# A change to a kernel

A Trainium2 kernel in Tile. Each change is traced through the code before it is run; then its result is given, and at the end why.

## The inputs

From the reference program:

~~~python
D_MODEL = 1024
BATCH = 1
SEQ = 256
DEPTH = 2
HEAD_DIM = 64
ATTN_WIDTH = D_MODEL // 2
ATTN_HEADS = ATTN_WIDTH // HEAD_DIM
KV_HEADS = 2
GROUP = ATTN_HEADS // KV_HEADS
IDX_HEADS = 16
IDX_DIM = 64
INDEX_TOPK = 256
Q_BLOCK = 128
CONV_WIDTH = D_MODEL // 4
CONV_KERNEL = 31
POOL_WIDTH = D_MODEL // 4
POOL_GROUPS = 4
POOL_GROUP_DIM = POOL_WIDTH // POOL_GROUPS
POOL_WINDOWS = (2, 4, 8, 16)
POOL_PAD = max(POOL_WINDOWS)
MIX_WIDTH = ATTN_WIDTH + CONV_WIDTH + POOL_WIDTH
D_FF = 4 * D_MODEL
PLE_DIM = 256
ROPE_THETA = 500000.0
ROPE_DIM = HEAD_DIM // 4
MAX_POS_OFFSET = 1024
NORM_EPS = 1e-6
LN_EPS = 1e-5
IN_SIZES = (
    ATTN_WIDTH,
    KV_HEADS * HEAD_DIM,
    KV_HEADS * HEAD_DIM,
    IDX_HEADS * IDX_DIM,
    IDX_DIM,
    IDX_HEADS,
    2 * CONV_WIDTH,
    POOL_WIDTH,
)
IN_WIDTH = int(sum(IN_SIZES))
IN_SPLITS = [int(v) for v in np.cumsum(IN_SIZES)[:-1]]
CHUNK = 64
EPS = 1e-6
LRU_WIDTH = D_MODEL
LRU_BLOCKS = 16
LRU_CONV = 4
LRU_C = 8.0
def setup_inputs(seed=0):
    out = dict(first_inputs(seed))
    for name, value in second_inputs(seed + 1).items():
        if name != "x":
            out[name + "_2"] = value
    return out
def setup_inputs(seed=0):
    import zlib
    import numpy as np
    out = dict(_drawn_inputs(seed))
    spreads = {}
    factors = {'conv_ln_b': 3.102,
     'ffn1_pre_g_2': 5.729,
     'ffn1_post_g_2': 8.0,
     'mix_pre_g_2': 2.745,
     'lru_conv_b_2': 5.661,
     'lru_b_a_2': 64.0,
     'lru_b_x_2': 64.0,
     'mix_post_g_2': 5.007,
     'ffn2_pre_g_2': 7.332,
     'ffn2_post_g_2': 26.484}
    for name, (base, spread) in spreads.items():
        noise = np.random.default_rng([zlib.crc32(name.encode()), seed]).standard_normal(out[name].shape)
        drawn = base * np.exp(spread * noise) if base else spread * noise
        out[name] = __import__('jax').numpy.asarray(drawn.astype(out[name].dtype))
    for name, factor in factors.items():
        out[name] = (out[name] * factor).astype(out[name].dtype)
    return out
~~~

## The kernel

This version passes the check below. Parts that the changes do not touch are left out, as marked.

~~~python
from contextlib import ExitStack
import numpy as np
import concourse.bass as bass
import concourse.tile as tile
from concourse import mybir
from concourse.masks import make_identity
from concourse._compat import with_exitstack
F32 = mybir.dt.float32
F32R = mybir.dt.float32r
BF16 = mybir.dt.bfloat16
I32 = mybir.dt.int32
AF = mybir.ActivationFunctionType
ALU = mybir.AluOpType
AX = mybir.AxisListType
P = 128
D = 1024
SEQ = 256
KD = D // P
LAG = 4
SLOTS = 8
RAW = 4
MID = 20
SMALL = 6
MP = 3
POOL_TAPS = 24
NEG = -1.0e30
GONE = -3.0e38
EPS = 1e-6
LN_EPS = 1e-5
WINDOWS = (2, 4, 8, 16)
CONV_K = 31
HIST = CONV_K - 1
DFF2 = 2816
GELU_C = 0.7978845608028654
MIX = {"xa": 0, "ya": 1024, "q": 2048, "k": 3072, "v": 4096, "g": 6144,
       "sb": 8192, "sc": 9216, "sh": 10240, "ga": 11264, "gb": 12288, "gc": 13312}
class Net:
    def __init__(self, ctx, tc, io, out):
        self.tc, self.nc, self.io, self.out = tc, tc.nc, io, out
        pool = lambda name, bufs, **k: ctx.enter_context(tc.tile_pool(name=name, bufs=bufs, **k))
# ... lines 41 to 45 left out
        self.ps = pool("ps", 2, space=bass.MemoryType.PSUM)
        self.cache = {}
        self.pos = [0, 0]
        self.who = 0
        self.last = [None, None]
        self.shared = {}
    def tile(self, shape, tag, dtype=F32, bufs=2, pool=None):
        return (pool or self.wk).tile(shape, dtype, tag=tag, name=tag, bufs=bufs)
    def mid(self, *shape):
        n = int(np.prod(shape))
        o = self.wk.tile([P, 528], F32, tag="mid", name="mid", bufs=MID)[:, :n]
        return o if len(shape) == 1 else self.shaped(o, shape)
    def small(self, *shape):
        n = int(np.prod(shape))
        o = self.wk.tile([P, 320], F32, tag="small", name="small", bufs=SMALL)[:, :n]
        return o if len(shape) == 1 else self.shaped(o, shape)
    @staticmethod
    def shaped(o, shape):
        names = "abcd"[:len(shape)]
        return o.rearrange("p (%s) -> p %s" % (" ".join(names), " ".join(names)), **dict(zip(names, shape)))
    def bank(self, tag):
        return self.ps.tile([P, 512], F32, tag=tag, name=tag, bufs={"mm": 2, "tr": 2, "acc": 4}[tag])
    def weights(self, t, load):
        i = self.pos[t]
        self.pos[t] += 1
        if t == 1:
            return self.cache.pop(i)
        nc = self.nc
        raw = self.raw_p.tile([P, 2, 512], F32, tag="raw", name="raw", bufs=RAW)
        hi = self.w_p.tile([P, 2, 512], F32R, tag="whi", name="whi", bufs=SLOTS)
        lo = self.w_p.tile([P, 2, 512], F32R, tag="wlo", name="wlo", bufs=SLOTS)
        width = load(raw)
        src = raw[:, :, :width]
        nc.scalar.activation(hi[:, :, :width], src, AF.Copy)
        nc.vector.tensor_sub(lo[:, :, :width], src, hi[:, :, :width].bitcast(F32))
        self.cache[i] = hi, lo
        return hi, lo
    def mm3(self, ps, lhs, k, rhs, j, width, start, stop):
        nc = self.nc
        xh, xl = lhs
        wh, wl = rhs
        o = ps[:, :width]
        nc.tensor.matmul(o, xh[:, k, :], wh[:, j, :width], start=start, stop=False)
        nc.tensor.matmul(o, xh[:, k, :], wl[:, j, :width], start=False, stop=False)
        self.last[self.who] = nc.tensor.matmul(o, xl[:, k, :], wh[:, j, :width], start=False, stop=stop)
    def cols(self, t, lhs, w, pieces, ps, ks=range(KD), first=True, last=True):
        ks = list(ks)
        width = sum(n for _, n in pieces)
        for c in range(0, len(ks), 2):
            k0 = ks[c]
            def load(raw):
                at = 0
                for c0, n in pieces:
                    src = w[k0 * P:(k0 + 2) * P, c0:c0 + n].rearrange("(k p) c -> p k c", p=P)
                    self.nc.sync.dma_start(raw[:, :, at:at + n], src)
                    at += n
                return width
            rhs = self.weights(t, load)
            for j in range(2):
                self.mm3(ps, lhs, k0 + j, rhs, j, width,
                         first and c + j == 0, last and c + j == len(ks) - 1)
            yield
    def rows(self, t, lhs, w, row0, nk, accs, first, last):
        for c in range(nk):
            def load(raw):
                self.nc.sync.dma_start(raw.rearrange("p h c -> p (h c)"),
                                       w[row0 + c * P:row0 + (c + 1) * P, :])
                return 512
            rhs = self.weights(t, load)
            for j in range(2):
                self.mm3(accs[j], lhs, c, rhs, j, 512, first and c == 0, last and c == nk - 1)
            yield
    def transpose(self, ps, j, src):
        self.nc.tensor.transpose(ps[:, j * P:(j + 1) * P], src, self.ident)
    def split(self, dst, k0, n, src):
        hi, lo = (d[:, k0:k0 + n, :] for d in dst)
        src = src.rearrange("p (k c) -> p k c", k=n)
        self.nc.scalar.activation(hi, src, AF.Copy)
        self.nc.vector.tensor_sub(lo, src, hi.bitcast(F32))
    def pair(self, n, tag, bufs):
        return (self.x_p.tile([P, n, P], F32R, tag=tag + "h", name=tag + "h", bufs=bufs),
                self.x_p.tile([P, n, P], F32R, tag=tag + "l", name=tag + "l", bufs=bufs))
    def turn(self, dst, k0, n, src):
        ps = self.bank("tr")
        for j in range(n):
            self.transpose(ps, j, src[:, j * P:(j + 1) * P])
        self.split(dst, k0, n, ps[:, :n * P])
    def turn_scaled(self, src, vec, c0):
        nc = self.nc
        dst = self.pair(KD, "x", 4)
        for half in range(2):
            ps = self.bank("tr")
            for j in range(4):
                self.transpose(ps, j, src[:, (4 * half + j) * P:(4 * half + j + 1) * P])
            for j in range(4):
                k = 4 * half + j
                s = ps[:, j * P:(j + 1) * P]
                g = vec[:, c0 + k:c0 + k + 1]
                self.last_act = nc.scalar.activation(dst[0][:, k, :], s, AF.Copy, scale=g)
                nc.vector.scalar_tensor_tensor(dst[1][:, k, :], s, g, dst[0][:, k, :].bitcast(F32),
                                               op0=ALU.mult, op1=ALU.subtract)
        return dst
    def rsqrt(self, sums, n, eps, half=False):
        g = self.nc.gpsimd
        m = sums[0].shape[-1]
        v = self.tile([P, 4], "rs_v", bufs=4)[:, :m]
        o = self.tile([P, 4], "rs_o", bufs=6)[:, :m]
        f = 4.0 if half else 1.0
        src = sums[0]
        if len(sums) == 2:
            g.tensor_add(v, sums[0], sums[1])
            src = v
        g.tensor_scalar(v, src, f / n, f * eps, op0=ALU.mult, op1=ALU.add)
        g.tensor_tensor(o, v, self.power[:, :m], op=ALU.pow)
        return o
    def sumsq(self, srcs):
        nc = self.nc
        ss = self.tile([P, 4], "ss", bufs=4)
        for j, src in enumerate(srcs):
            junk = self.tile([P, 1024], "junk", BF16, bufs=1)
            nc.scalar.activation(junk[:, :src.shape[-1]], src, AF.Square, accum_out=ss[:, j:j + 1])
        return [ss[:, j:j + 1] for j in range(len(srcs))]
    def scaled(self, src, f, tag):
        o = self.tile([P, 1], tag, bufs=4)
        self.nc.vector.tensor_scalar(o, src, f, None, op0=ALU.mult)
        return o
    def pre_norm(self, t, vec, c0):
        h = self.h[t]
        x = self.turn_scaled(h, vec, c0)
        with self.tc.issue_after(self.last_act.ins):
            ss = self.sumsq([h])
        return x, self.rsqrt(ss, D, EPS)
    def add_normed(self, t, accs, gain, half):
        nc, h = self.nc, self.h[t]
        r = self.rsqrt(self.sumsq(accs), D, EPS, half)
        tmp = [self.mid(512) for _ in range(2)]
        for j in range(2):
            nc.vector.tensor_mul(tmp[j], accs[j], gain[j])
        for j in range(2):
            c = slice(512 * j, 512 * j + 512)
            nc.vector.scalar_tensor_tensor(h[:, c], tmp[j], r, h[:, c], op0=ALU.mult, op1=ALU.add)
    def share(self, t, key, make):
        if t == 0:
            self.shared[key] = make()
        return self.shared[key]
    def gain(self, t, key, src):
        def make():
            halves = [self.mid(512) for _ in range(2)]
            for j, g in enumerate(halves):
                self.nc.sync.dma_start(g, src[512 * j:512 * j + 512].partition_broadcast(P))
            return halves
        return self.share(t, key, make)
    def setup(self):
        nc, io, cp = self.nc, self.io, self.cp
        self.h = [cp.tile([P, D], F32, tag="h%d" % t, name="h%d" % t) for t in range(2)]
        a = cp.tile([P, 86], F32, tag="v10", name="v1")
# ... lines 202 to 204 left out
        self.ident = cp.tile([P, P], F32, tag="ident", name="ident")
        make_identity(nc, self.ident)
        self.poolw = cp.tile([P, 2, P], F32, tag="poolw", name="poolw")
        nc.gpsimd.memset(self.poolw, 0.0)
        self.power = cp.tile([P, 4], F32, tag="power", name="power")
        nc.gpsimd.memset(self.power, -0.5)
        self.v1, self.v2 = [a], []
        for l in range(2):
            if l:
                a = cp.tile([P, 86], F32, tag="v11", name="v1")
                nc.scalar.dma_start(a, io["vec1"][1])
                self.v1.append(a)
            b = cp.tile([P, 112], F32, tag="v2%d" % l, name="v2")
            nc.scalar.dma_start(b, io["vec2"][l])
            self.v2.append(b)
    def setup_next(self):
        nc, io, cp = self.nc, self.io, self.cp
        self.rope1 = [self.rope_table(io["positions"][t], io["freq"][0:8], 8, "ra%d" % t) for t in range(2)]
        self.rope2 = [self.rope_table(io["positions_2"][t], io["freq"][8:136], P, "rb%d" % t) for t in range(2)]
        self.causal = cp.tile([P, SEQ], F32, tag="causal", name="causal")
# ... lines 225 to 227 left out
        self.cnt = cp.tile([P, 2, 16], F32, tag="cnt", name="cnt")
        nc.scalar.dma_start(self.cnt, io["pool_count"])
        self.decay = cp.tile([P, 4, 2, P], F32, tag="decay", name="decay")
        nc.scalar.dma_start(self.decay, io["decay"])
        self.hln = []
        for l in range(2):
            w = cp.tile([P, 4], F32, tag="hln%d" % l, name="hln")
            nc.vector.tensor_scalar(w, self.v1[l][:, 18:22], 0.5, None, op0=ALU.mult)
            self.hln.append(w)
    def setup_late(self):
        nc, cp = self.nc, self.cp
        self.lam = []
        for l in range(2):
            w = cp.tile([P, KD], F32, tag="lam%d" % l, name="lam")
# ... lines 242 to 247 left out
            nc.scalar.activation(e, e, AF.Exp)
            nc.vector.tensor_scalar(q, e, 1.0, None, op0=ALU.add)
            nc.scalar.activation(w, q, AF.Ln)
            d = self.small(KD)
            nc.vector.tensor_scalar(d, q, -1.0, None, op0=ALU.add)
            nc.vector.tensor_sub(d, e, d)
            nc.vector.reciprocal(q, q)
            nc.vector.tensor_mul(d, d, q)
            nc.vector.tensor_add(w, w, d)
            nc.vector.tensor_scalar(m, m, 0.0, None, op0=ALU.max)
            nc.vector.tensor_add(w, w, m)
            nc.vector.tensor_scalar(w, w, -2.0, None, op0=ALU.mult)
            self.lam.append(w)
        self.hb = []
        for l in range(2):
            w = cp.tile([P, 16], F32, tag="hb%d" % l, name="hb")
            nc.vector.tensor_scalar(w, self.v2[l][:, 64:80], 0.5, None, op0=ALU.mult)
            self.hb.append(w)
    def rope_table(self, pos, freq, n, tag):
        nc, cp = self.nc, self.cp
        pi_i = self.tile([P, 1], "rp_i", I32, bufs=2)
        nc.scalar.dma_start(pi_i, pos)
        pf = self.tile([P, 1], "rp_f", bufs=2)
# ... lines 271 to 273 left out
        nc.scalar.dma_start(a, freq.partition_broadcast(P))
        nc.vector.tensor_scalar(a, a, pf, None, op0=ALU.mult)
        nc.vector.tensor_scalar(k, a, float(1.0 / (2.0 * np.pi)), 12582912.0, op0=ALU.mult, op1=ALU.add)
        nc.vector.tensor_scalar(k, k, -12582912.0, None, op0=ALU.add)
        c1 = 6.28125
        c2 = float(np.float32(np.round((2.0 * np.pi - c1) * 2.0 ** 20) / 2.0 ** 20))
# ... lines 280 to 284 left out
        cos = cp.tile([P, 2, n], F32, tag=tag + "c", name=tag + "c")
        sin = cp.tile([P, 2, n], F32, tag=tag + "s", name=tag + "s")
        nc.scalar.activation(sin[:, 1, :], a, AF.Sin)
        nc.vector.tensor_scalar(sin[:, 0, :], sin[:, 1, :], -1.0, None, op0=ALU.mult)
        nc.vector.tensor_scalar(k, a, -1.0, None, op0=ALU.mult)
        nc.vector.tensor_tensor(a, a, k, op=ALU.max)
        nc.vector.tensor_scalar(a, a, -1.0, float(np.pi / 2), op0=ALU.mult, op1=ALU.add)
# ... lines 292 to 294 left out
    def turned(self, a, b, x, table, n):
        v = self.nc.vector
        cos, sin = table
        m = cos.shape[-1]
        v.tensor_mul(a, x, cos[:, None, :, :].to_broadcast([P, n, 2, m]))
        for i in range(2):
            v.tensor_mul(b[:, :, i, :], x[:, :, 1 - i, :], sin[:, None, i, :].to_broadcast([P, n, m]))
    def block1(self, t, l):
        nc, io = self.nc, self.io
        vec = self.v1[l]
        w_in = io["w_in"][l]
        kT = self.share(t, ("kT", l), lambda: self.tile([P, SEQ], "kT", bufs=1))
        kiT = self.share(t, ("kiT", l), lambda: self.tile([P, SEQ], "kiT", bufs=1))
        vv = self.share(t, ("v", l), lambda: self.tile([P, 2, P], "vv", bufs=1))
        mine = slice(t * P, (t + 1) * P)
        x, r = self.pre_norm(t, vec, 0)
        hr = self.scaled(r, 0.5, "hr")
        qT = self.mid(4, P)
        qiT = [self.mid(4, P) for _ in range(2)]
        y = self.pair(KD, "x", 4)
        self.local_start(t, l)
        ps = self.bank("mm")
        yield from self.cols(t, x, w_in, [(2384, 256)], ps)
        a = self.small(256)
        nc.scalar.activation(a, ps[:, :256], AF.Copy, scale=r)
        self.local_fill(t, self.pool_in, 16, a)
        ps = self.bank("mm")
        yield from self.cols(t, x, w_in, [(1872, 512)], ps)
        a = self.small(256)
        th = self.small(256)
        nc.scalar.activation(a, ps[:, :256], AF.Copy, scale=hr)
        nc.scalar.activation(th, ps[:, 256:], AF.Tanh, scale=hr)
        nc.vector.scalar_tensor_tensor(a, th, 1.0, a, op0=ALU.add, op1=ALU.mult)
        self.local_fill(t, self.conv_in, HIST, a)
        if t == 1:
            self.pool_all()
            self.conv_all(l)
        S = (t + 1) * P
        idx = self.small(SEQ)[:, :S]
        ps = self.bank("mm")
        yield from self.cols(t, x, w_in, [(1536, 336)], ps)
        u = self.mid(512)
        wi = self.tile([P, 16], "wi", bufs=2)
        nc.scalar.activation(u[:, :320], ps[:, :320], AF.Copy, scale=r)
        nc.scalar.activation(wi, ps[:, 320:336], AF.Copy, scale=r)
        self.rotate(t, u[:, 0:320], 5)
        nc.vector.tensor_copy(u[:, 384:448], u[:, 256:320])
        nc.vector.tensor_copy(u[:, 448:512], u[:, 256:320])
        tr = self.bank("tr")
        for j, c in enumerate((384, 0, 128)):
            self.transpose(tr, j, u[:, c:c + P])
        nc.vector.tensor_copy(kiT[:, mine], tr[:, :P])
        nc.scalar.copy(qiT[1][:, 2:4, :].rearrange("p a b -> p (a b)"), tr[:, P:3 * P])
        self.score_index(t, 3, wi, qiT, kiT, idx, True)
        ps = self.bank("mm")
        yield from self.cols(t, x, w_in, [(640, 128), (512, 128), (768, 256)], ps)
        u = self.mid(512)
        nc.scalar.activation(u[:, 128:], ps[:, 128:], AF.Copy, scale=r)
        nc.scalar.activation(vv[:, t, :], ps[:, :128], AF.Copy, scale=r)
        self.rotate(t, u[:, 128:512], 6)
        tr = self.bank("tr")
        for j, c in enumerate((256, 384, 128)):
            self.transpose(tr, j, u[:, c:c + P])
        nc.scalar.copy(qiT[0][:, 0:2, :].rearrange("p a b -> p (a b)"), tr[:, :2 * P])
        nc.vector.tensor_copy(kT[:, mine], tr[:, 2 * P:3 * P])
        self.score_index(t, 0, wi, qiT, kiT, idx, False)
        ps = self.bank("mm")
        yield from self.cols(t, x, w_in, [(1024, 512)], ps)
        u = self.mid(512)
        nc.scalar.activation(u, ps, AF.Copy, scale=r)
        self.rotate(t, u, 8)
        tr = self.bank("tr")
        for j in range(4):
            self.transpose(tr, j, u[:, j * P:(j + 1) * P])
        for b in range(2):
            nc.scalar.copy(qiT[b][:, 2 - 2 * b:4 - 2 * b, :].rearrange("p a b -> p (a b)"),
                           tr[:, 2 * b * P:2 * (b + 1) * P])
        self.score_index(t, 1, wi, qiT, kiT, idx, False)
        self.score_index(t, 2, wi, qiT, kiT, idx, False)
        self.select(t, idx)
        self.pool_finish(t, l, y)
        self.conv_finish(t, l, y)
        ps = self.bank("mm")
        yield from self.cols(t, x, w_in, [(0, 512)], ps)
        u = self.mid(512)
        nc.scalar.activation(u.rearrange("p (g k d) -> p k g d", g=4, k=2),
                             ps.rearrange("p (k g d) -> p k g d", g=4, k=2), AF.Copy, scale=r)
        self.rotate(t, u, 8)
        tr = self.bank("tr")
        for j in range(4):
            self.transpose(tr, j, u[:, j * P:(j + 1) * P])
        nc.scalar.copy(qT.rearrange("p a b -> p (a b)"), tr)
        self.attention(t, idx, qT, kT, vv, y)
        g = self.gain(t, ("mixpost", l), io["norm_mix_post"][l])
        accs = [self.bank("acc"), self.bank("acc")]
        for ks, first in ((range(4, 8), True), (range(4), False)):
            for j in range(2):
                yield from self.cols(t, y, io["w_out"][l], [(512 * j, 512)], accs[j], ks, first, not first)
        self.add_normed(t, accs, g, False)
        x, r = self.pre_norm(t, vec, 8)
        g = self.gain(t, ("mlppost", l), io["norm_mlp_post"][l])
        accs = [self.bank("acc"), self.bank("acc")]
        todo = None
        for c in range(8):
            ps = self.bank("mm")
            yield from self.cols(t, x, io["w_up"][l], [(512 * c, 512)], ps)
            s = self.mid(512)
            nc.scalar.activation(s, ps, AF.Relu, scale=r)
            nc.vector.tensor_mul(s, s, s)
            m = self.pair(4, "m", MP)
            self.turn(m, 0, 4, s)
            if todo:
                yield from self.rows(t, todo[0], io["w_down"][l], 512 * todo[1], 4, accs, todo[1] == 0, False)
            todo = (m, c)
        yield from self.rows(t, todo[0], io["w_down"][l], 512 * todo[1], 4, accs, False, True)
        self.add_normed(t, accs, g, False)
        pe = self.small(256)
        nc.sync.dma_start(pe, io["p"][l, t * P:(t + 1) * P, :])
        pT = self.pair(4, "m", MP)
        self.turn(pT, 0, 2, pe)
        accs = [self.bank("mm"), self.bank("mm")]
        yield from self.rows(t, pT, io["ple_proj"][l], 0, 2, accs, True, True)
        ple = [self.mid(512) for _ in range(2)]
        for j in range(2):
# ... lines 419 to 421 left out
        for half in range(2):
            self.turn(x, 4 * half, 4, h[:, 512 * half:512 * half + 512])
        for j in range(2):
            ps = self.bank("mm")
            yield from self.cols(t, x, io["ple_gate"][l], [(512 * j, 512)], ps)
            c = slice(512 * j, 512 * j + 512)
            s = self.mid(512)
# ... lines 429 to 431 left out
    def rotate(self, t, u, n):
        x = u.rearrange("p (h s d) -> p h s d", s=8, d=8)[:, :, 0:2, :]
        a, b = (self.tile([P, 8, 2, 8], tag, bufs=1)[:, :n] for tag in ("ro_a", "ro_b"))
        self.turned(a, b, x, self.rope1[t], n)
        self.nc.vector.tensor_add(x, a, b)
    def score_index(self, t, jj, wi, qiT, kiT, idx, first):
        nc = self.nc
        S = (t + 1) * P
        banks = [self.bank("acc") for _ in range(2)]
        for i in range(2):
            for e in range(2):
                q = slice(64 * e, 64 * e + 64)
                nc.tensor.matmul(banks[e][:, i * S:(i + 1) * S], qiT[jj // 2][q, 2 * (jj % 2) + i, :], kiT[q, :S],
                                 start=True, stop=True)
        for e in range(2):
            rl = self.mid(512)
            nc.scalar.activation(rl[:, :2 * S], banks[e][:, :2 * S], AF.Relu)
            for i in range(2):
                hd = 4 * jj + 2 * i + e
                before = self.causal[:, P - t * P:SEQ] if first and e == i == 0 else idx
                nc.vector.scalar_tensor_tensor(idx, rl[:, i * S:(i + 1) * S], wi[:, hd:hd + 1], before,
                                               op0=ALU.mult, op1=ALU.add)
    def select(self, t, idx):
        nc = self.nc
        for j in range(8):
            m8 = self.tile([P, 8], "m8", bufs=2)
            nc.vector.max(m8, idx)
            nc.vector.match_replace(idx, m8, idx, GONE)
        nc.vector.tensor_scalar(idx, idx, -2.0e38, NEG, op0=ALU.is_gt, op1=ALU.mult)
        last = idx[:, t * P:(t + 1) * P]
        nc.vector.tensor_add(last, last, self.causal[:, P:])
    def attention(self, t, idx, qT, kT, vv, y):
        nc = self.nc
        S = (t + 1) * P
        nt = t + 1
        sc = [self.mid(2, SEQ) for _ in range(4)]
        mx = self.tile([P, 4, 2], "mx", bufs=2)
        for gg in range(2):
            banks = [self.bank("acc") for _ in range(2)]
            for i in range(2):
                for e in range(2):
                    q = slice(64 * e, 64 * e + 64)
                    nc.tensor.matmul(banks[e][:, i * S:(i + 1) * S], qT[q, 2 * gg + i, :], kT[q, :S],
                                     start=True, stop=True)
            for e in range(2):
                for i in range(2):
                    nc.vector.tensor_tensor_reduce(
                        sc[2 * gg + i][:, e, :S], banks[e][:, i * S:(i + 1) * S], idx, scale=1.0, scalar=GONE,
                        op0=ALU.add, op1=ALU.max, accum_out=mx[:, 2 * gg + i, e:e + 1])
        nm = self.tile([P, 4, 2], "nm", bufs=2)
        nc.vector.tensor_scalar(nm, mx, -0.125, None, op0=ALU.mult)
        sm = self.tile([P, 4, 2], "sm", bufs=2)
        per = 4 // nt
        pT = []
        for c in range(8 // per):
            tr = self.bank("tr")
            p = self.mid(per, nt, P)
            pT.append(p)
            for n in range(per):
                g, e = divmod(c * per + n, 2)
                s = sc[g][:, e, :S]
                nc.scalar.activation(s, s, AF.Exp, scale=0.125, bias=nm[:, g, e:e + 1],
                                     accum_out=sm[:, g, e:e + 1])
                for b in range(nt):
                    self.transpose(tr, n * nt + b, s[:, b * P:(b + 1) * P])
            if c % 2:
                nc.vector.tensor_copy(p.rearrange("p a b c -> p (a b c)"), tr)
            else:
                nc.scalar.copy(p.rearrange("p a b c -> p (a b c)"), tr)
        nc.vector.reciprocal(sm, sm)
        po = self.bank("acc")
        for i in range(8):
            g, e = divmod(i, 2)
            for b in range(nt):
                nc.tensor.matmul(po[:, 64 * (4 * e + g):64 * (4 * e + g) + 64], pT[i // per][:, i % per, b, :],
                                 vv[:, b, 64 * e:64 * e + 64], start=(b == 0), stop=(b == nt - 1))
        o = self.mid(512)
        nc.vector.tensor_mul(o.rearrange("p (e g d) -> p e g d", e=2, g=4),
                             po.rearrange("p (e g d) -> p e g d", e=2, g=4),
                             sm.rearrange("p g e -> p e g")[:, :, :, None].to_broadcast([P, 2, 4, 64]))
        self.turn(y, 0, 4, o)
    def local_start(self, t, l):
        nc, io = self.nc, self.io
        if t:
            return
        self.pw = self.mid(2, 256)
        nc.sync.dma_start(self.pw, io["conv_pw"][l].rearrange("(k p) c -> p k c", p=P))
        src = io["pool_w"][l].rearrange("(a b) c d -> b c a d", b=2)
        for b in range(2):
            nc.sync.dma_start(self.poolw[64 * b:64 * b + 64, :, 64 * b:64 * b + 64], src[b])
        self.pool_in = [self.mid(16 + SEQ) for _ in range(2)]
        self.conv_in = [self.tile([P, HIST + SEQ], "cvi%d" % j, bufs=1) for j in range(2)]
        for j in range(2):
            nc.vector.memset(self.pool_in[j][:, :16], 0.0)
            nc.vector.memset(self.conv_in[j][:, :HIST], 0.0)
    def local_fill(self, t, bufs, n, a):
        tr = self.bank("tr")
        for j in range(2):
            self.transpose(tr, j, a[:, j * P:(j + 1) * P])
        for j in range(2):
            self.nc.scalar.copy(bufs[j][:, n + t * P:n + (t + 1) * P], tr[:, j * P:(j + 1) * P])
    def pool_all(self):
        v = self.nc.vector
        W = 16 + SEQ
        self.pool_out = self.mid(2, SEQ)
        for j in range(2):
            x = self.pool_in[j]
            sums = {1: x}
            for w in (1, 2, 4, 8)[:2 + 2 * j]:
                lo = 2 * w - 1
                part = slice(0, P) if 2 * w < WINDOWS[2 * j + 1] else slice(64, P)
                nxt = self.small(W)
                v.tensor_add(nxt[part, lo:], sums[w][part, lo:], sums[w][part, w - 1:W - w])
                sums[2 * w] = nxt
            win = sums[WINDOWS[2 * j + 1]]
            v.tensor_copy(win[0:64, 16:], sums[WINDOWS[2 * j]][0:64, 16:])
            o = self.pool_out[:, j, :]
            v.scalar_tensor_tensor(o, win[:, 16:], self.cnt[:, j, 15:16], x[:, 16:], op0=ALU.mult, op1=ALU.subtract)
            v.tensor_mul(win[:, 16:32], win[:, 16:32], self.cnt[:, j, :])
            v.tensor_sub(o[:, 0:16], win[:, 16:32], x[:, 16:32])
    def pool_finish(self, t, l, y):
        nc, vec = self.nc, self.v1[l]
        ps = self.bank("tr")
        for j in range(2):
            nc.tensor.matmul(ps[:, j * P:(j + 1) * P], self.poolw[:, j, :],
                             self.pool_out[:, j, t * P:(t + 1) * P], start=True, stop=True)
        for j in range(2):
            s = ps[:, j * P:(j + 1) * P]
            sc = vec[:, 22 + j:23 + j]
            nc.scalar.activation(y[0][:, 6 + j, :], s, AF.Copy, scale=sc)
            nc.vector.scalar_tensor_tensor(y[1][:, 6 + j, :], s, sc, y[0][:, 6 + j, :].bitcast(F32),
                                           op0=ALU.mult, op1=ALU.subtract)
    def conv_all(self, l):
        nc, vec = self.nc, self.v1[l]
        self.conv_out = [self.tile([P, SEQ], "cvo%d" % j, bufs=1) for j in range(2)]
        for j, mine in ((0, range(POOL_TAPS, CONV_K)), (1, range(CONV_K))):
            w = vec[:, 24 + CONV_K * j:24 + CONV_K * (j + 1)]
            x, o = self.conv_in[j], self.conv_out[j]
            for n, k in enumerate(mine):
                if n == 0:
                    nc.vector.tensor_scalar(o, x[:, k:k + SEQ], w[:, k:k + 1], vec[:, 16 + j:17 + j],
                                            op0=ALU.mult, op1=ALU.add)
                else:
                    nc.vector.scalar_tensor_tensor(o, x[:, k:k + SEQ], w[:, k:k + 1], o,
                                                   op0=ALU.mult, op1=ALU.add)
        w = vec[:, 24:24 + CONV_K]
        x, o = self.conv_in[0], self.conv_out[0]
        acc = None
        for k in range(POOL_TAPS):
            part = self.tile([P, SEQ], "part", bufs=2)
            nc.gpsimd.tensor_mul(part, x[:, k:k + SEQ], w[:, k:k + 1].to_broadcast([P, SEQ]))
            if acc is not None:
                nc.gpsimd.tensor_add(part, part, acc)
            acc = part
        if acc is not None:
            nc.gpsimd.tensor_add(o, o, acc)
    def conv_finish(self, t, l, y):
        nc, vec, pw = self.nc, self.v1[l], self.pw
        tr = self.bank("tr")
        with self.tc.issue_after(self.last[t].ins):
            for j in range(2):
                self.transpose(tr, j, self.conv_out[j][:, t * P:(t + 1) * P])
        st = self.tile([P, 6], "bns", bufs=2)
        mv = self.tile([P, 2], "bna", bufs=2)
        nc.vector.bn_stats(st, tr[:, :256])
        nc.vector.bn_aggr(mv, st)
        r = self.rsqrt([mv[:, 1:2]], 1.0, LN_EPS)
        n = self.small(256)
        nc.vector.tensor_scalar(n, tr[:, :256], mv[:, 0:1], r, op0=ALU.subtract, op1=ALU.mult)
        tr = self.bank("tr")
        z = self.small(2, P)
        th = self.small(2, P)
        hl = self.hln[l]
        for j in range(2):
            self.transpose(tr, j, n[:, j * P:(j + 1) * P])
        for j in range(2):
            src = tr[:, j * P:(j + 1) * P]
            nc.scalar.activation(z[:, j, :], src, AF.Identity, scale=hl[:, j:j + 1], bias=hl[:, 2 + j:3 + j])
        nc.scalar.activation(th, z, AF.Tanh)
        nc.vector.scalar_tensor_tensor(z, th, 1.0, z, op0=ALU.add, op1=ALU.mult)
        ps = self.bank("tr")
        for d in range(2):
            for k in range(2):
                nc.tensor.matmul(ps[:, d * P:(d + 1) * P], pw[:, k, d * P:(d + 1) * P], z[:, k, :],
                                 start=(k == 0), stop=(k == 1))
        self.split(y, 4, 2, ps[:, :2 * P])
    def swiglu(self, t, l, name, c0):
        nc, io = self.nc, self.io
        x, r = self.pre_norm(t, self.v2[l], c0)
        g = self.gain(t, (name, l), io[name + "_post_g_2"][l])
        hr = self.scaled(r, 0.5, "hr")
        hrr = self.tile([P, 1], "hrr", bufs=4)
        nc.vector.tensor_mul(hrr, hr, r)
        w1, w2 = io[name + "_w_in_2"][l], io[name + "_w_out_2"][l]
        accs = [self.bank("acc"), self.bank("acc")]
        todo = None
        for c in range(11):
            ps = self.bank("mm")
            yield from self.cols(t, x, w1, [(256 * c, 256), (DFF2 + 256 * c, 256)], ps)
            th = self.small(256)
            up = self.small(256)
            nc.scalar.activation(th, ps[:, :256], AF.Tanh, scale=hr)
            nc.scalar.activation(up, ps[:, 256:], AF.Copy, scale=hrr)
            nc.vector.scalar_tensor_tensor(th, th, 1.0, ps[:, :256], op0=ALU.add, op1=ALU.mult)
            nc.vector.tensor_mul(th, th, up)
            m = self.pair(4, "m", MP)
            self.turn(m, 0, 2, th)
            if todo:
                yield from self.rows(t, todo[0], w2, 256 * todo[1], 2, accs, todo[1] == 0, False)
            todo = (m, c)
        yield from self.rows(t, todo[0], w2, 256 * todo[1], 2, accs, False, True)
        self.add_normed(t, accs, g, True)
    def gated(self, t, x, hr, w, name, accs, mix):
        nc = self.nc
        for j in range(2):
            ps = self.bank("mm")
            yield from self.cols(t, x, w, [(MIX[name] + 512 * j, 512)], ps)
            th = self.mid(512)
            nc.scalar.activation(th, ps, AF.Tanh, scale=hr)
            if name == "ga":
                nc.vector.scalar_tensor_tensor(mix[j], th, 1.0, accs[j], op0=ALU.add, op1=ALU.mult)
            else:
                nc.vector.scalar_tensor_tensor(th, th, 1.0, accs[j], op0=ALU.add, op1=ALU.mult)
                nc.vector.tensor_add(mix[j], mix[j], th)
    def history(self, t, key, buf, n):
        if t == 0:
            self.nc.vector.memset(buf[:, :, :n], 0.0)
            self.shared[key] = buf
        else:
            self.nc.vector.tensor_copy(buf[:, :, :n], self.shared[key][:, :, P:])
    def features(self, ps, scale, buf, k0, n):
        nc = self.nc
        s = self.mid(512)
        nc.scalar.activation(s, ps, AF.Copy, scale=scale)
        tr = self.bank("tr")
        for i in range(4):
            self.transpose(tr, i, s[:, i * P:(i + 1) * P])
        nc.scalar.copy(buf[:, k0:k0 + 4, n:], tr.rearrange("p (k c) -> p k c", k=4))
    def mixer(self, t, l):
        nc, io = self.nc, self.io
# ... lines 672 to 675 left out
        rr = self.tile([P, 1], "rr", bufs=4)
        nc.vector.tensor_mul(rr, r, r)
        parts = []
        for j in range(2):
            ps = self.bank("mm")
            yield from self.cols(t, x, w, [(MIX["xa"] + 512 * j, 512)], ps)
            buf = self.mid(4, 3 + P)
            self.features(ps, r, buf, 0, 3)
            self.history(t, ("xa", l, j), buf, 3)
            parts.append(self.lru_gates(t, l, j, buf))
        ha = self.recurrence(t, l, parts)
        y = self.pair(KD, "x", 4)
        for j in range(2):
            ps = self.bank("mm")
            yield from self.cols(t, x, w, [(MIX["ya"] + 512 * j, 512)], ps)
            v = self.mid(512)
            z = self.mid(512)
# ... lines 693 to 704 left out
        mix = [self.mid(512) for _ in range(2)]
        todo = None
        for hd in range(4):
            ps = self.bank("mm")
            yield from self.cols(t, x, w, [(MIX["q"] + 256 * hd, 256), (MIX["k"] + 256 * hd, 256)], ps)
            sT = self.ret_scores(t, l, hd, r, ps)
            ps = self.bank("mm")
# ... lines 712 to 729 left out
        bufs = [self.mid(4, 2 + P) for _ in range(2)]
# ... lines 731 to 767 left out
        accs = [self.bank("acc"), self.bank("acc")]
# ... lines 769 to 778 left out
        accs = [self.bank("acc"), self.bank("acc")]
        yield from self.rows(t, y, io["w_mix_out_2"][l], 0, KD, accs, True, True)
        self.add_normed(t, accs, gpost, False)
    def block_diagonal(self, t, l, n, j):
        def make():
            o = self.mid(4, P)
            self.nc.gpsimd.memset(o, 0.0)
            src = self.io["lru_w_%s_2" % n][l].rearrange("(a b) i j -> b i a j", b=2)
            for b in range(2):
                self.nc.sync.dma_start(o[64 * b:64 * b + 64, :, 64 * b:64 * b + 64], src[b][:, 4 * j:4 * j + 4, :])
            return o
        return self.share(t, ("lru", l, n, j), make)
# ... lines 791 to 819 left out
        for _ in range(3):
# ... lines 821 to 825 left out
    def recurrence(self, t, l, parts):
# ... lines 827 to 829 left out
        if t == 0:
            self.shared[("ha", l)] = self.tile([P, KD], "hlast", bufs=2)
# ... lines 832 to 850 left out
        tr = self.bank("tr")
# ... lines 852 to 856 left out
        ks = [qk] if t == 0 else [qk, self.shared[("qk", l, hd, 0)]]
# ... lines 858 to 864 left out
    def ret_out(self, t, l, hd, hr, sT, g):
        nc = self.nc
        po = self.bank("mm")
        for i in range(t + 1):
            nc.tensor.matmul(po, sT[:, i, :], self.shared[("rv", l, hd, t - i)], start=(i == 0), stop=(i == t))
        rs = self.rsqrt(self.sumsq([po]), 512, EPS)
        sc = self.tile([P, 1], "rsc", bufs=2)
        nc.vector.tensor_mul(sc, rs, hr)
        nc.vector.scalar_tensor_tensor(g, po, sc, g, op0=ALU.mult, op1=ALU.mult)
        m = self.pair(4, "m", MP)
        self.turn(m, 0, 4, g)
        return m
    def program(self, t, layers):
        for b, l in layers:
            if b == 1:
                yield from self.block1(t, l)
            else:
                yield from self.swiglu(t, l, "ffn1", 0)
                yield from self.mixer(t, l)
                yield from self.swiglu(t, l, "ffn2", 16)
        self.nc.scalar.dma_start(self.out[t * P:(t + 1) * P, :], self.h[t])
# ... lines 886 to 890 left out
        live = [True, True]
# ... lines 892 to 906 left out
LAYERS = ((1, 0), (1, 1), (2, 0), (2, 1))
@with_exitstack
def build(ctx, tc, io, out, layers=LAYERS):
    Net(ctx, tc, io, out).run(layers)
_BIG = ["w_in", "conv_pw", "pool_w", "w_out", "norm_mix_post", "w_up", "w_down", "norm_mlp_post",
# ... lines 912 to 949 left out
def kernel(**inputs):
    import concourse.bacc as bacc
    from concourse.bass_utils import run_bass_kernel_spmd
    nc = bacc.Bacc("TRN2", target_bir_lowering=False, num_devices=1)
    arrays = _pack(inputs)
    io = {k: nc.dram_tensor(k, v.shape, mybir.dt.from_np(v.dtype), kind="ExternalInput").ap()
          for k, v in arrays.items()}
    out = nc.dram_tensor("out", (SEQ, D), F32, kind="ExternalOutput").ap()
    with tile.TileContext(nc) as tc:
        build(tc, io, out)
    r = run_bass_kernel_spmd(nc, [arrays], core_ids=[0])
    return r.results[0]["out"].reshape(1, SEQ, D)
~~~

## The check

Each version is built for the chip and then run in the instruction-level simulator with its race detector on. The run must end, and the outputs must be finite and agree with the reference within bounds. A version can fail by a data race, a semaphore race, a deadlock, NaN or inf, wrong values, a read of memory that it has not written, or a refusal by the build. The simulator fills memory that was never written with NaN and refuses most reads of bytes that still belong to an earlier tile. Tile gives a tile its slot at its first write; tiles of one tag take their slots in the order in which the code first writes them, while other ready work may be reordered; a deadlock over slots is found when the kernel is built.

## Change 1, to the kernel above

~~~diff
--- before.py
+++ after.py
@@ -49,6 +49,7 @@
         self.who = 0
         self.last = [None, None]
         self.shared = {}
+        self.chains = [([], []), ([], [])]
     def tile(self, shape, tag, dtype=F32, bufs=2, pool=None):
         return (pool or self.wk).tile(shape, dtype, tag=tag, name=tag, bufs=bufs)
     def mid(self, *shape):
@@ -104,6 +105,7 @@
             for j in range(2):
                 self.mm3(ps, lhs, k0 + j, rhs, j, width,
                          first and c + j == 0, last and c + j == len(ks) - 1)
+            self.tick(t)
             yield
     def rows(self, t, lhs, w, row0, nk, accs, first, last):
         for c in range(nk):
@@ -114,7 +116,24 @@
             rhs = self.weights(t, load)
             for j in range(2):
                 self.mm3(accs[j], lhs, c, rhs, j, 512, first and c == 0, last and c == nk - 1)
+            self.tick(t)
             yield
+    def after(self, t, steps, side=0):
+        self.chains[t][side].append(steps)
+    def tick(self, t):
+        for chain in self.chains[t]:
+            while chain:
+                try:
+                    next(chain[0])
+                    break
+                except StopIteration:
+                    chain.pop(0)
+    def drain(self, t, side=(0, 1)):
+        for i in side:
+            chain = self.chains[t][i]
+            while chain:
+                for _ in chain.pop(0):
+                    pass
     def transpose(self, ps, j, src):
         self.nc.tensor.transpose(ps[:, j * P:(j + 1) * P], src, self.ident)
     def split(self, dst, k0, n, src):
@@ -130,6 +149,9 @@
         for j in range(n):
             self.transpose(ps, j, src[:, j * P:(j + 1) * P])
         self.split(dst, k0, n, ps[:, :n * P])
+    def turned_later(self, dst, n, src):
+        self.turn(dst, 0, n, src)
+        yield
     def turn_scaled(self, src, vec, c0):
         nc = self.nc
         dst = self.pair(KD, "x", 4)
@@ -317,7 +339,7 @@
         yield from self.cols(t, x, w_in, [(2384, 256)], ps)
         a = self.small(256)
         nc.scalar.activation(a, ps[:, :256], AF.Copy, scale=r)
-        self.local_fill(t, self.pool_in, 16, a)
+        self.after(t, self.local_fill(t, self.pool_in, 16, a))
         ps = self.bank("mm")
         yield from self.cols(t, x, w_in, [(1872, 512)], ps)
         a = self.small(256)
@@ -325,71 +347,88 @@
         nc.scalar.activation(a, ps[:, :256], AF.Copy, scale=hr)
         nc.scalar.activation(th, ps[:, 256:], AF.Tanh, scale=hr)
         nc.vector.scalar_tensor_tensor(a, th, 1.0, a, op0=ALU.add, op1=ALU.mult)
-        self.local_fill(t, self.conv_in, HIST, a)
-        if t == 1:
-            self.pool_all()
-            self.conv_all(l)
+        self.after(t, self.local_fill(t, self.conv_in, HIST, a, l))
         S = (t + 1) * P
         idx = self.small(SEQ)[:, :S]
+        wi = self.tile([P, 16], "wi", bufs=2)
+        score = lambda jj: self.score_index(t, jj, wi, qiT, kiT, idx, jj == 3)
+        flat = lambda q: q.rearrange("p a b -> p (a b)")
+        def keys_index(u):
+            tr = self.bank("tr")
+            for j, c in enumerate((384, 0, 128)):
+                self.transpose(tr, j, u[:, c:c + P])
+            nc.vector.tensor_copy(kiT[:, mine], tr[:, :P])
+            nc.scalar.copy(flat(qiT[1][:, 2:4, :]), tr[:, P:3 * P])
+            yield
+            score(3)
+            yield
+        def keys(u):
+            tr = self.bank("tr")
+            for j, c in enumerate((256, 384, 128)):
+                self.transpose(tr, j, u[:, c:c + P])
+            nc.scalar.copy(flat(qiT[0][:, 0:2, :]), tr[:, :2 * P])
+            nc.vector.tensor_copy(kT[:, mine], tr[:, 2 * P:3 * P])
+            yield
+            score(0)
+            yield
+        def queries_index(u):
+            tr = self.bank("tr")
+            for j in range(4):
+                self.transpose(tr, j, u[:, j * P:(j + 1) * P])
+            for b in range(2):
+                nc.scalar.copy(flat(qiT[b][:, 2 - 2 * b:4 - 2 * b, :]), tr[:, 2 * b * P:2 * (b + 1) * P])
+            yield
+            score(1)
+            score(2)
+            self.select(t, idx)
+            yield
+        def queries(u):
+            tr = self.bank("tr")
+            for j in range(4):
+                self.transpose(tr, j, u[:, j * P:(j + 1) * P])
+            nc.scalar.copy(flat(qT), tr)
+            yield
+            yield from self.attention(t, idx, qT, kT, vv, y)
         ps = self.bank("mm")
         yield from self.cols(t, x, w_in, [(1536, 336)], ps)
         u = self.mid(512)
-        wi = self.tile([P, 16], "wi", bufs=2)
         nc.scalar.activation(u[:, :320], ps[:, :320], AF.Copy, scale=r)
         nc.scalar.activation(wi, ps[:, 320:336], AF.Copy, scale=r)
         self.rotate(t, u[:, 0:320], 5)
         nc.vector.tensor_copy(u[:, 384:448], u[:, 256:320])
         nc.vector.tensor_copy(u[:, 448:512], u[:, 256:320])
-        tr = self.bank("tr")
-        for j, c in enumerate((384, 0, 128)):
-            self.transpose(tr, j, u[:, c:c + P])
-        nc.vector.tensor_copy(kiT[:, mine], tr[:, :P])
-        nc.scalar.copy(qiT[1][:, 2:4, :].rearrange("p a b -> p (a b)"), tr[:, P:3 * P])
-        self.score_index(t, 3, wi, qiT, kiT, idx, True)
+        self.after(t, keys_index(u))
         ps = self.bank("mm")
         yield from self.cols(t, x, w_in, [(640, 128), (512, 128), (768, 256)], ps)
         u = self.mid(512)
         nc.scalar.activation(u[:, 128:], ps[:, 128:], AF.Copy, scale=r)
         nc.scalar.activation(vv[:, t, :], ps[:, :128], AF.Copy, scale=r)
         self.rotate(t, u[:, 128:512], 6)
-        tr = self.bank("tr")
-        for j, c in enumerate((256, 384, 128)):
-            self.transpose(tr, j, u[:, c:c + P])
-        nc.scalar.copy(qiT[0][:, 0:2, :].rearrange("p a b -> p (a b)"), tr[:, :2 * P])
-        nc.vector.tensor_copy(kT[:, mine], tr[:, 2 * P:3 * P])
-        self.score_index(t, 0, wi, qiT, kiT, idx, False)
+        self.after(t, keys(u))
         ps = self.bank("mm")
         yield from self.cols(t, x, w_in, [(1024, 512)], ps)
         u = self.mid(512)
         nc.scalar.activation(u, ps, AF.Copy, scale=r)
         self.rotate(t, u, 8)
-        tr = self.bank("tr")
-        for j in range(4):
-            self.transpose(tr, j, u[:, j * P:(j + 1) * P])
-        for b in range(2):
-            nc.scalar.copy(qiT[b][:, 2 - 2 * b:4 - 2 * b, :].rearrange("p a b -> p (a b)"),
-                           tr[:, 2 * b * P:2 * (b + 1) * P])
-        self.score_index(t, 1, wi, qiT, kiT, idx, False)
-        self.score_index(t, 2, wi, qiT, kiT, idx, False)
-        self.select(t, idx)
-        self.pool_finish(t, l, y)
-        self.conv_finish(t, l, y)
+        self.after(t, queries_index(u))
         ps = self.bank("mm")
         yield from self.cols(t, x, w_in, [(0, 512)], ps)
         u = self.mid(512)
         nc.scalar.activation(u.rearrange("p (g k d) -> p k g d", g=4, k=2),
                              ps.rearrange("p (k g d) -> p k g d", g=4, k=2), AF.Copy, scale=r)
         self.rotate(t, u, 8)
-        tr = self.bank("tr")
-        for j in range(4):
-            self.transpose(tr, j, u[:, j * P:(j + 1) * P])
-        nc.scalar.copy(qT.rearrange("p a b -> p (a b)"), tr)
-        self.attention(t, idx, qT, kT, vv, y)
+        self.after(t, queries(u))
+        self.pool_finish(t, l, y)
+        self.after(t, self.conv_finish(t, l, y), 1)
         g = self.gain(t, ("mixpost", l), io["norm_mix_post"][l])
         accs = [self.bank("acc"), self.bank("acc")]
-        for ks, first in ((range(4, 8), True), (range(4), False)):
+        for ks in (range(6, 8), range(4, 6), range(4)):
+            if ks[0] == 4:
+                self.drain(t, (1,))
+            elif ks[0] == 0:
+                self.drain(t)
             for j in range(2):
-                yield from self.cols(t, y, io["w_out"][l], [(512 * j, 512)], accs[j], ks, first, not first)
+                yield from self.cols(t, y, io["w_out"][l], [(512 * j, 512)], accs[j], ks, ks[0] == 6, ks[0] == 0)
         self.add_normed(t, accs, g, False)
         x, r = self.pre_norm(t, vec, 8)
         g = self.gain(t, ("mlppost", l), io["norm_mlp_post"][l])
@@ -402,7 +441,7 @@
             nc.scalar.activation(s, ps, AF.Relu, scale=r)
             nc.vector.tensor_mul(s, s, s)
             m = self.pair(4, "m", MP)
-            self.turn(m, 0, 4, s)
+            self.after(t, self.turned_later(m, 4, s))
             if todo:
                 yield from self.rows(t, todo[0], io["w_down"][l], 512 * todo[1], 4, accs, todo[1] == 0, False)
             todo = (m, c)
@@ -478,6 +517,7 @@
                     nc.vector.tensor_tensor_reduce(
                         sc[2 * gg + i][:, e, :S], banks[e][:, i * S:(i + 1) * S], idx, scale=1.0, scalar=GONE,
                         op0=ALU.add, op1=ALU.max, accum_out=mx[:, 2 * gg + i, e:e + 1])
+        yield
         nm = self.tile([P, 4, 2], "nm", bufs=2)
         nc.vector.tensor_scalar(nm, mx, -0.125, None, op0=ALU.mult)
         sm = self.tile([P, 4, 2], "sm", bufs=2)
@@ -499,6 +539,7 @@
             else:
                 nc.scalar.copy(p.rearrange("p a b c -> p (a b c)"), tr)
         nc.vector.reciprocal(sm, sm)
+        yield
         po = self.bank("acc")
         for i in range(8):
             g, e = divmod(i, 2)
@@ -509,7 +550,9 @@
         nc.vector.tensor_mul(o.rearrange("p (e g d) -> p e g d", e=2, g=4),
                              po.rearrange("p (e g d) -> p e g d", e=2, g=4),
                              sm.rearrange("p g e -> p e g")[:, :, :, None].to_broadcast([P, 2, 4, 64]))
+        yield
         self.turn(y, 0, 4, o)
+        yield
     def local_start(self, t, l):
         nc, io = self.nc, self.io
         if t:
@@ -524,12 +567,16 @@
         for j in range(2):
             nc.vector.memset(self.pool_in[j][:, :16], 0.0)
             nc.vector.memset(self.conv_in[j][:, :HIST], 0.0)
-    def local_fill(self, t, bufs, n, a):
+    def local_fill(self, t, bufs, n, a, l=None):
         tr = self.bank("tr")
         for j in range(2):
             self.transpose(tr, j, a[:, j * P:(j + 1) * P])
         for j in range(2):
             self.nc.scalar.copy(bufs[j][:, n + t * P:n + (t + 1) * P], tr[:, j * P:(j + 1) * P])
+        if t == 1 and l is not None:
+            self.pool_all()
+            self.conv_all(l)
+        yield
     def pool_all(self):
         v = self.nc.vector
         W = 16 + SEQ
@@ -598,6 +645,7 @@
         r = self.rsqrt([mv[:, 1:2]], 1.0, LN_EPS)
         n = self.small(256)
         nc.vector.tensor_scalar(n, tr[:, :256], mv[:, 0:1], r, op0=ALU.subtract, op1=ALU.mult)
+        yield
         tr = self.bank("tr")
         z = self.small(2, P)
         th = self.small(2, P)
@@ -609,12 +657,14 @@
             nc.scalar.activation(z[:, j, :], src, AF.Identity, scale=hl[:, j:j + 1], bias=hl[:, 2 + j:3 + j])
         nc.scalar.activation(th, z, AF.Tanh)
         nc.vector.scalar_tensor_tensor(z, th, 1.0, z, op0=ALU.add, op1=ALU.mult)
+        yield
         ps = self.bank("tr")
         for d in range(2):
             for k in range(2):
                 nc.tensor.matmul(ps[:, d * P:(d + 1) * P], pw[:, k, d * P:(d + 1) * P], z[:, k, :],
                                  start=(k == 0), stop=(k == 1))
         self.split(y, 4, 2, ps[:, :2 * P])
+        yield
     def swiglu(self, t, l, name, c0):
         nc, io = self.nc, self.io
         x, r = self.pre_norm(t, self.v2[l], c0)
@@ -635,7 +685,7 @@
             nc.vector.scalar_tensor_tensor(th, th, 1.0, ps[:, :256], op0=ALU.add, op1=ALU.mult)
             nc.vector.tensor_mul(th, th, up)
             m = self.pair(4, "m", MP)
-            self.turn(m, 0, 2, th)
+            self.after(t, self.turned_later(m, 2, th))
             if todo:
                 yield from self.rows(t, todo[0], w2, 256 * todo[1], 2, accs, todo[1] == 0, False)
             todo = (m, c)
~~~

### Trace

**Step 1. The diff, hunk by hunk.**
- `__init__`: adds `self.chains`, two Python lists of generators per `t`.
- `cols` and `rows`: call `self.tick(t)` after each chunk's matmuls and before `yield`.
- `after`, `tick`, `drain`: queue generators, advance each side by one step, or run a side to its end.
- `turned_later`: wraps `turn` for `m` (tag "tr", tags "mh"/"ml").
- `block1`: both `local_fill` calls become deferred, with `pool_all`/`conv_all` inside the second for t=1.
- `block1`: `keys_index`, `keys`, `queries_index` and `queries` become generators over "tr", "acc", "mid", and the `idx` tile of tag "small".
- `block1`: `pool_finish` moves after the query projection, and `conv_finish` goes to side 1.
- `w_out`: order becomes ks 6..7, 4..5, 0..3, with `drain` calls between them.
- MLP and `swiglu`: `turn` becomes deferred.
- `attention`, `local_fill`, `conv_finish`: gain `yield`s.

**Step 2. Does `tick` lose steps?** `next(chain[0])` runs up to a yield and breaks. On `StopIteration` the generator is popped and the next one runs in the same tick, so an exhausted generator costs no tick. Each body is thus emitted once if enough ticks or a drain follow.

**Step 3. Is `m` written before `rows` reads it?** In the MLP, `turned_later` for c=0 is queued, and the four ticks of c=1's `cols` emit it before `rows` reads `todo[0]`. For c=7, `rows` of c=6 ticks four times, so m7 is written before the last `rows`. In `swiglu`, `rows` has two chunks, and its first tick emits the turn for c=10. The last `rows` comes later. The order holds.

**Step 4. Is every part of `y` written before `w_out` reads it?** Parts 6..7 come from `self.pool_finish(t, l, y)`, called directly. Parts 4..5 come from `conv_finish`, and `self.drain(t, (1,))` completes it before ks 4..5. Parts 0..3 come from `self.turn(y, 0, 4, o)`, and `self.drain(t)` runs before ks 0..3. The start flag is `ks[0] == 6` with c=0, j=0; the stop flag is `ks[0] == 0` at the last k. Each acc bank gets one start and one stop, so accumulation is sound.

**Step 5. Do `kiT`, `kT`, `idx` and `pool_out` have writers first?** `keys_index` copies `kiT` before `score(3)`, whose `first` is true and which writes `idx`. In side 0 it comes before `score(0)`, `score(1)` and `score(2)`. `wi` is written before `after`. `pool_all` for t=1 is emitted at t=1's ninth chunk; t=0's `pool_finish` now follows its chunk 24. `run` is partly left out, but `LAG = 4` and eight weight slots keep the streams within eight chunks, so 9+8 is below 24.

**Step 6. Tick positions of `queries`.** Each four-chunk `cols` gives four ticks, and each earlier generator has at most two steps, so side 0 is empty before `queries` is appended. `w_out` has 2 chunks (ks 6..7 for j=0, 1), 2 chunks (ks 4..5), then 4 chunks (ks 0..3), eight in all. Tick 1 emits the transposes and the copy into `qT`. Tick 2 emits the first part of `attention`: four "acc" banks, two at a time, and the first writes of the `sc` tiles in tag "mid". The matmuls of chunks 1 and 2 are emitted before their ticks, so `accs[0]` and `accs[1]` are first written before `attention` asks for banks.

**Step 7. Is "acc" wide enough for t=0?** "acc" has 4 bufs. At t=0's tick 2, t=0 holds 2 for `w_out` and needs 2 for scores. t=1, four chunks behind, is in its query projection, and its `score_index` banks end with a Relu that needs no later acc tile. These fit in turn.

**Step 8. And for t=1?** Take t=1 four chunks behind. When t=1 ends `w_out` chunk 2, t=0 has ended about chunk 6 of its eight. t=0's two `accs` are live, since `add_normed(0)` comes only after chunk 8. t=1's two `accs` are live too, having received their start matmuls. That is 4 of 4. `attention(1)` then writes `banks[e]`, the fifth tile. In the old code the whole of `attention` came before t=1's `accs`, so only t=0's two stood beside its two score banks.

**Step 9. Can t=0 simply run ahead and free its banks?** Its remaining chunks 7 and 8 do not depend on `attention(1)`, and other ready work may be reordered past the blocked matmul. So a fifth request by itself is only a wait. The release of t=0's `accs` needs all readers, which include `nc.vector.tensor_mul(tmp[j], accs[j], gain[j])` in `add_normed`. Its `tmp` is `self.mid(512)`, tag "mid".

**Step 10. Can `tmp` be written?** Tiles of one tag are first written in code order. The `sc` tiles of `attention(1)` are "mid" tiles first written by `tensor_tensor_reduce` in t=1's tick 2, before `add_normed(0)` in the code. That reduce reads `banks[e]`, which has no slot. The cycle is:
- t=1's score bank waits for an acc slot;
- t=0's `accs` wait for `tmp` to be written;
- `tmp` waits for its turn behind `sc`;
- `sc` waits for the score bank.

The other two holders, t=1's `accs`, are freed only by `add_normed(1)`, which follows `attention(1)` through `y` parts 0..3. No holder can release.

**Step 11. How much rests on unseen lines?** The loop of `run` is left out. The cycle needs t=1's second `w_out` chunk to be emitted before `add_normed(0)`, so a lag below about six chunks. `LAG = 4` fits this with a margin of one chunk either way for how alternation begins. A lag of seven would escape this cycle.

**Step 12. Remaining places.** `mid` around t=1's attention holds roughly `pw`, `pool_out`, two gain halves, `qT`, `u`, four `sc` and four `pT` tiles, which is under 20. `conv_finish` reads `self.last[t].ins`, set by many matmuls already. The new generators bring no new operand kinds; PSUM is read by scalar and vector only. "tr" tiles are each consumed within one step.

**Step 13. Weighing.** Data order, flags and writers hold. The fault is slots: four live accumulators across the two streams while `attention(1)` still needs score banks, closed into a cycle by the order of tag "mid". It would be met when the kernel is built, before any value is computed. The forecast is a deadlock, with the doubt resting on the unseen interleaving in `run`.

Verdict before the run: it deadlocks (chance of passing: 17 in 100).

### Result

The version deadlocked.

~~~text
DeadlockException: Deadlock detected!
Tile acc_1429 (needed by I-1431, InstMatmult from kernel.py::513) is waiting for a slot of tag 'acc' (without tag= or offset=, a tile's tag is its name) of pool 'ps' (bufs=4); all of that tag's slots are held by acc_1104, acc_1105, acc_1379, acc_1380.
Tile whi_1704 (needed by I-1707, InstActivation from kernel.py::80) is waiting for a slot of tag 'whi' (without tag= or offset=, a tile's tag is its name) of pool 'w' (bufs=8); all of that tag's slots are held by whi_1353, whi_1407, whi_1459, whi_1524, whi_1619, whi_1644, whi_1662, whi_1680.
Tile raw_1841 (needed by I-1844, InstDMACopy from kernel.py::113) is waiting for a slot of tag 'raw' (without tag= or offset=, a tile's tag is its name) of pool 'raw' (bufs=4); all of that tag's slots are held by raw_1703, raw_1782, raw_1800, raw_1818.
If the tiles on a line above must be live at the same time, raise bufs= for their tag or give some of them another tag.
  line 1008, in kernel: with tile.TileContext(nc) as tc:
~~~

## Trying a fix

Steps 8 and 10 found it: acc_1429 is a score bank of `attention` for t=1; acc_1104, acc_1105 and acc_1379, acc_1380 are the two streams' accumulators. The whi_1704 and raw_1841 lines follow. `po` needs the same cure; "tr" holds nothing across a yield.

~~~diff
--- before.py
+++ after.py
@@ -507,5 +507,5 @@
         mx = self.tile([P, 4, 2], "mx", bufs=2)
         for gg in range(2):
-            banks = [self.bank("acc") for _ in range(2)]
+            banks = [self.bank("tr") for _ in range(2)]
             for i in range(2):
                 for e in range(2):
@@ -541,5 +541,5 @@
         nc.vector.reciprocal(sm, sm)
         yield
-        po = self.bank("acc")
+        po = self.bank("tr")
         for i in range(8):
             g, e = divmod(i, 2)
~~~

Attention asks for no "acc" bank, so four accumulators fit four slots. "tr" then carries two score banks, one softmax bank or `po`, each read within its own step, so its two slots suffice and PSUM stays at eight banks. In code order "mid" and "small" stay within 20 and 6 at a lag of four. The doubt is the unseen loop of `run` and a fault the deadlock hid; passing is likely. Chance of passing: 86 in 100.

The patched version passed the check.

The run confirms that the build completes and the check passes with score banks and `po` in tag "tr"; it was not run on a chip. The patch cures the shortage and keeps all deferred steps. It gives up separate slots: the score banks and `po` now share two "tr" slots with the transposes. That `po` also had to move was not tested on its own. The statement that "tr" holds nothing across a yield is recounted for printed lines; in left-out lines it is a guess, and so is the lag of four behind the counts of "mid" and "small".

## Why change 1 failed

The deciding rule is first-write order within a tag, together with the buffer count: a holder is released by its last reader, and that reader's own output tile can stand in line behind a tile whose first write needs the one that is waiting. Before the change each stream ran all of `attention` before it took `accs`, so score banks met at most the other stream's pair.

On a chip. The build stops while the instructions are being ordered, so no program exists and nothing reaches a chip.

The trace in hindsight. The forecast of a deadlock was right, and steps 8 and 10 decided it. The message bears out the four full "acc" slots; it prints no "mid" line, so that link remains a reading of the code. Step 11 rested on the left-out loop of `run`, and the deadlock agrees with its assumed lag; the lag that would escape remains untested. Step 12's "mid" total was a rough list, and the patched version passed with it. Its account of "tr" is what the repair rests on.

To carry over. When deferred work is emitted after its stream has opened long-lived tiles of a tag that the work also needs, add up that tag's live buffers over all interleaved streams. Then follow each holder's release through the first-write order of the other tags it needs.
